# A change to a kernel

A Trainium2 kernel in raw Bass. Each change is traced through the code before it is run; then its result is given, and at the end why.

## The inputs

From the reference program:

~~~python
D_MODEL = 1024
BATCH = 1
SEQ = 256
DEPTH = 2
GRID_W = 64
CTX_LEN = 256
EPS = 1e-6
ROPE_BASE = 10000.0
QBLK = 128
HEAD_DIM = 64
SWA_HEADS = 4
SWA_KV_HEADS = 2
WINDOW = 128
DIFF_HEADS = 4
DIFF_QK_DIM = 32
DIFF_V_DIM = 64
MLA_HEADS = 4
MLA_Q_RANK = 192
MLA_KV_RANK = 128
MLA_NOPE = 64
MLA_ROPE = 32
MLA_V = 64
GDN_HEADS = 4
GDN_DK = 64
GDN_DV = 64
GDN_CONV = 5
GDN_CHUNK = 64
GDN_QKV = 2 * GDN_HEADS * GDN_DK + GDN_HEADS * GDN_DV
N_EXPERTS = 64
N_GROUPS = 8
TOPK_GROUPS = 4
TOP_K = 6
EXPERT_FF = 256
SHARED_FF = 256
ROUTED_SCALE = 2.5
MOE_BLOCK = 128
IN_SPLITS = (
    SWA_HEADS * HEAD_DIM,
    SWA_KV_HEADS * HEAD_DIM,
    SWA_KV_HEADS * HEAD_DIM,
    DIFF_HEADS * 2 * DIFF_QK_DIM,
    DIFF_HEADS * 2 * DIFF_QK_DIM,
    DIFF_HEADS * DIFF_V_DIM,
    MLA_Q_RANK,
    MLA_KV_RANK,
    MLA_ROPE,
    GDN_QKV,
    GDN_HEADS * GDN_DV,
    GDN_HEADS,
    GDN_HEADS,
    GDN_HEADS,
    GDN_HEADS,
)
IN_WIDTH = sum(IN_SPLITS)
~~~

The reference program's inputs, by name, type and shape:

~~~text
x: float32 [1, 256, 1024]
c: float32 [1, 1024]
ctx: float32 [1, 256, 1024]
c_ctx: float32 [1024]
w_ada: float32 [2, 1024, 6144]
b_ada: float32 [2, 6144]
norm1_g: float32 [2, 1024]
norm2_g: float32 [2, 1024]
w_in: float32 [2, 1024, 2672]
w_out: float32 [2, 1024, 1024]
swa_sinks: float32 [2, 4]
diff_lq1: float32 [2, 32]
diff_lk1: float32 [2, 32]
diff_lq2: float32 [2, 32]
diff_lk2: float32 [2, 32]
diff_norm_g: float32 [2, 64]
mla_q_norm_g: float32 [2, 192]
mla_kv_norm_g: float32 [2, 128]
mla_w_uq: float32 [2, 192, 384]
mla_w_ukv: float32 [2, 128, 512]
gdn_conv_w: float32 [2, 5, 768]
gdn_a_log_f: float32 [2, 4]
gdn_a_log_b: float32 [2, 4]
gdn_dt_bias_f: float32 [2, 4]
gdn_dt_bias_b: float32 [2, 4]
gdn_norm_g: float32 [2, 64]
moe_w_router: float32 [2, 1024, 64]
moe_bias: float32 [2, 64]
moe_w_gate: float32 [2, 64, 1024, 256]
moe_w_up: float32 [2, 64, 1024, 256]
moe_w_down: float32 [2, 64, 256, 1024]
shared_w_gate: float32 [2, 1024, 256]
shared_w_up: float32 [2, 1024, 256]
shared_w_down: float32 [2, 256, 1024]
final_norm_g: float32 [1024]
~~~

## The kernel

This version passes the check below. Parts that the changes do not touch are left out, as marked.

~~~python
from contextlib import ExitStack
import math
import numpy as np
import concourse.bass as bass
from concourse import mybir
from concourse.alu_op_type import AluOpType as ALU
ACT = mybir.ActivationFunctionType
AX = mybir.AxisListType
F32 = mybir.dt.float32
I32 = mybir.dt.int32
P = 128
D, KD = 1024, 1024 // P
SEQ = 256
T, NT, NLAT = 512, 4, 2
DEPTH = 2
# ... lines 16 to 20 left out
SLOT = KD * 768
# ... lines 22 to 102 left out
class Steps:
# ... lines 104 to 113 left out
    def done(self, engine, step, layer, *at, by=1):
        name = self.name(engine, step, layer)
        self.count[name] = self.count.get(name, 0) + by
        key = (engine, step, layer, *at)
        assert key not in self.seen, key
        self.seen[key] = self.count[name]
        return self.sem(name), by
    def after(self, engine, step, layer, *at):
        name = self.name(engine, step, layer)
        value = self.known[(engine, step, layer, *at)] if self.known else 1
        return self.sem(name), value
LATE = [(0, j, h) for j in range(3, 8) for h in range(2)] + [(1, j, h) for j in range(8) for h in range(2)]
def ring_chunks():
    late = [(l, 'half', 2 * j + h, 4 + k % 2) for k, (l, j, h) in enumerate(LATE)]
    first = ([(0, 'ada', j, j) for j in range(3)] + [(0, 'in', 3, 0), (0, 'in', 0, 1)] + late[:8] + [(0, 'in', 1, 0)]
             + late[8:16] + [(0, 'in', 2, 1)] + late[16:24] + [(0, 'mla', 0, 0)] + late[24:]
             + [(0, 'out', 0, 1), (0, 'out', 1, 0), (0, 'router', 0, 2), (0, 'shared', 0, 1)])
    second = [(1, 'in', 3, 0), (1, 'in', 0, 1), (1, 'in', 1, 2), (1, 'in', 2, 0), (1, 'mla', 0, 1), (1, 'out', 0, 0), (1, 'out', 1, 1),
              (1, 'router', 0, 2), (1, 'shared', 0, 0)]
# ... lines 133 to 141 left out
def build(nc, io, out, known):
    with ExitStack() as ctx:
        st = Steps(nc, ctx, known)
        done, after = st.done, st.after
        def sb(name, n, parts=P, dt=F32):
# ... lines 147 to 152 stand in the diff
        h_t = sb('h_t', KD * T)
        rows = [sb(f'rows{l}', P) for l in range(DEPTH)]
        cols = [sb(f'cols{l}', 118) for l in range(DEPTH)]
        BCW = 192 + 128 + 64 + 64 + 4 + 64 + 128 + 16
        bc = [sb(f'bc{l}', BCW) for l in range(DEPTH)]
        mod = [sb(f'mod{l}', 96) for l in range(DEPTH)]
        amp = [sb(f'amp{l}', 32) for l in range(DEPTH)]
        small = sb('small', 128)
        cond = sb('cond', KD * 32)
        flags = sb('flags', DEPTH, dt=I32)
        ARENA = 21296
        arena = sb('arena', ARENA)
        bank = [ctx.enter_context(nc.psum_tensor(f'bank{b}', [P, 512], F32)) for b in range(8)]
        def C(name):
            return cst[:, CO[name][0]:CO[name][1]]
        def area(at, *dims, parts=P, dt=None):
            n = int(np.prod(dims))
            assert at + n <= ARENA, (at, n)
            v = arena[0:parts, at:at + n]
            if dt is not None:
                v = v.bitcast(dt)
            if len(dims) == 2:
                v = v.rearrange("p (a b) -> p a b", b=dims[1])
            if len(dims) == 3:
                v = v.rearrange("p (a b c) -> p a b c", b=dims[1], c=dims[2])
            return v, at + n
        ident, ones = C('ident'), C('ones')
        xT = x_t[:].rearrange("p (c t) -> p c t", t=T)
        hT = h_t[:].rearrange("p (c t) -> p c t", t=T)
        Y = h_t[:].rearrange("p (i n) -> p i n", n=D)
# ... lines 183 to 187 left out
        DZ, at = area(0, NT, 272)
        GP, at_gdn = area(at, 6, 520)
        x_rows, _ = area(at_gdn, NT, D)
        AV, at = area(at_gdn, NT, 128)
        BV, at = area(at, NT, 256)
        QMT, at_pa = area(at, 4, T, parts=96)
        CC, _ = area(at, NT, 352)
        rstd_s, n_at = area(at, T)
        rstd_t, n_at = area(n_at, T)
        PA, at_pb = area(at_pa, NT, 384)
        QM, _ = area(at_pa, NT, 384)
        PX3, _ = area(at_pa, 3, 512)
        PB, at_qa = area(at_pb, NT, 512)
        KMT, _ = area(at_pb, 4, T, parts=96)
        DD, _ = area(at_pb, NT, 8, 64)
# ... lines 203 to 209 stand in the diff
        DSQ = ring[:, KD * 512:KD * 512 + NT * 4 * 64].rearrange("p (i n) -> p i n", n=64)
        DKT, at = area(at, 2, T)
        CV, _ = area(at, 6, T)
        PX = [PX3[:, q] for q in range(3)] + [area(at + 512, 512)[0]] + [ring[:, 2 * SLOT + 2048 + 512 * q:2 * SLOT + 2560 + 512 * q] for q in range(4)]
        CQT, at = area(at, 2, T, parts=96)
        CKT, at = area(at, T)
        KV, at = area(at, NT, 512)
# ... lines 217 to 222 stand in the diff
        RINV, at = area(at, NT, 16)
        ESINK, at = area(at, NT, 4)
        SST, at = area(at, NT, 4)
        GT, _ = area(NT * 272, NT, 768)
        at = at_gdn + 6 * T
        GQ, at = area(at, NT, 512, parts=64)
        GK, at = area(at, NT, 512, parts=64)
        at_w = at + 8 * NT * 8
        GA, at = area(ARENA - 256, NT, 8)
        GG, at = area(at, NT, 8)
        GB, at = area(at, NT, 8)
        GC, at = area(at, NT, 8)
        GN, at = area(at, NT, 8)
        GW, _ = area(at, NT * 8)
        GD, at = area(at, NT, 8)
        EG, at = area(at, NT, 8)
        EKD, at = area(at, NT, 8)
        BEG = GA
        QSQ = ring[:, 2 * SLOT:2 * SLOT + NT * 8 * 64].rearrange("p (i n) -> p i n", n=64)
        GSQ, _ = area(at_w, NT * 4, 64)
        blocks = [arena[:, q:q + 512] for q in list(range(at_gdn, at_gdn + 3072 - 511, 512)) + list(range(at_w, ARENA - 256 - 511, 512))]
        blocks += [ring[:, q:q + 512] for q in range(2 * SLOT, 3 * SLOT, 512)]
# ... lines 245 to 253 left out
        YT, _ = area(at_gdn, KD, T)
        WK, at = area(0, NT, 6)
        WS, at = area(at, NT)
        VT, at = (arena[0:NE, at:at + T], at + T)
        LST, at = (arena[0:NE, at:at + T], at + T)
        LEFT, at = area(at, 1)
        COLS = NE * (T // CAP + 1)
        KEYS, at = area(at, NE, parts=NE)
        PERM, at = area(at, NE, parts=NE)
        RANKC, at = area(at, 8, parts=NE)
        MASK, at = area(at, NT, NE)
        EID, at = area(at, NE, parts=1, dt=I32)
        CODI, at = (arena[:, at:at + COLS].bitcast(I32), at + COLS)
        TOKI, at = (arena[:, at:at + COLS].bitcast(I32), at + COLS)
        cix, at = (arena[:, at:at + 3].bitcast(I32), at + 3)
        tix, at = (arena[:, at:at + 3].bitcast(I32), at + 3)
        at_sh = at
        HR, _ = area(at_sh, NT, D)
        xg, at = area(at, 3, D)
        SH1, _ = area(at + 2 * T, 2, T)
        SH2, _ = area(at + 4 * T, 2, T)
        xgT, at = area(at, 2, D)
        sg, at = area(at, 2, FF)
        hh, at = area(at, 2, FF)
        hhT, at = area(at, 2, FF)
        extra_at, fifth_at = ARENA - SLOT, ARENA - 2 * SLOT
        assert at <= fifth_at, (at, fifth_at)
        rstd2_s, at = area(fifth_at, T)
        rstd2_t, at = area(at, T)
        LG, at = area(at, NT, 64)
        CH, at = area(at, NT, 64)
        TOP8, at = area(at, NT * 8, 8)
        GSC, at = area(at, NT, 8)
        GT8, at = area(at, NT, 8)
        GIX, at = area(at, NT, 8, dt=I32)
        GIF, at = area(at, NT, 8)
        GMK, at = area(at, NT, 8)
        OHG, at = area(at, NT * 4, 8)
        E8, at = area(at, NT, 8)
        EIX, at = area(at, NT, 8, dt=I32)
        EIF, at = area(at, NT, 8)
        OH, at = area(at, NT * 6, 64)
        OH2, at = area(at, NT * 6, 64)
        VC, at = area(at, NT, 64)
        SCORES, at = area(at, T)
        SHIFT, at = area(at, 2)
# ... lines 300 to 303 left out
        rows_at, at = area(at_sh, 12, D)
# ... lines 305 to 311 left out
        def chunk(l, kind, j=0):
            return slot(SLOT_OF[l, kind, j])
        def loaded(l, kind, j=0):
            return st.sem(f'slot{SLOT_OF[l, kind, j]}_loaded'), 48 * (TURN_OF[l, kind, j] + 1)
# ... lines 316 to 341 left out
        PIECES = [(0, 0, 384, [(PA, 0, 0, 256), (PA, 256, 256, 128)]),
# ... lines 343 to 366 left out
        def m_sem(l, name):
            return st.sem(f'{name}_{l}')
# ... lines 369 to 378 left out
        def load_rows(queue, l):
            def row(dst, n, src):
                queue.dma_start(rows[l][dst:dst + n, :], src).then_inc(*done('DMA', 'rows.all', l, dst, by=16))
# ... lines 382 to 391 left out
        def _(sp):
            def load_chunk(l, kind, j):
                before = BEFORE[l, kind, j]
                if kind == 'router':
                    sp.wait_ge(*after('DVE', 'gdn.end', l))
                elif before:
                    sp.wait_ge(*freed(*before))
                elif l > 0 and (kind, j) != ('in', 3):
                    sp.wait_ge(*after('PE', 'comb.turn', l - 1, SLOT_OF[l, kind, j] + 1))
                elif l > 0:
                    sp.wait_ge(*after('DMA', f'comb{NT - 1}.rows', 0, l - 1))
                    sp.wait_ge(m_sem(l - 1, 'down_done'), len(moe_units(l - 1)))
                v, s = chunk(l, kind, j), st.sem(f'slot{SLOT_OF[l, kind, j]}_loaded')
                def put(dst, src):
                    sp.dma_start(dst, src).then_inc(s, 16)
# ... lines 407 to 413 left out
                if kind == 'in':
                    src = io['w_in'][l].rearrange("(k p) n -> p k n", p=P)
# ... lines 416 to 439 left out
                                     'router': ('rt.logits', l, tiles(l) - 1), 'shared': ('sh.down', l, 7)}[kind])
            def load_expert(l, e, n, gu_sem, dn_sem):
# ... lines 442 to 444 left out
                sp.dma_start(gu[:, 0], w[0].rearrange("(p k) n -> p k n", k=KD)).then_inc(gu_sem, 16)
                sp.dma_start(gu[:, 1], w[1].rearrange("(p k) n -> p k n", k=KD)).then_inc(gu_sem, 16)
                sp.dma_start(dn, w[2].rearrange("(p k) n -> p k n", k=2)).then_inc(dn_sem, 16)
            def load_unit(l, u):
                unit, n0 = moe_units(l)[u], loads_of(l)[u]
                rows = [io[k][l] for k in ('moe_w_gate', 'moe_w_up', 'moe_w_down')]
                at_e = []
                for m, r in enumerate(unit):
                    n = n0 + m
                    if r < FIXED:
                        at_e.append([w[r] for w in rows])
                    else:
                        e = sp.value_load(EID[0:1, r:r + 1], min_val=0, max_val=NE - 1)
                        at_e.append([w[bass.ds(e, 1)].rearrange("o a b -> (o a) b") for w in rows])
                    gu, _ = expert_views(expert_slot(l, n))
                    if n >= SLOTS:
                        sp.wait_ge(m_sem(l, 'up_done'), unit_of(l, n - SLOTS) + 1)
                    elif n == 4:
                        sp.wait_ge(*after('DVE', 'rt.wts', l))
                    elif n > 0:
                        sp.wait_ge(*freed(l, *EXPERT_AFTER[n]))
                    else:
                        sp.wait_ge(*after('DVE', 'gdn.end', l))
                    for g in range(2):
                        sp.dma_start(gu[:, g], at_e[m][g].rearrange("(p k) n -> p k n", k=KD)).then_inc(st.sem(f'gu{n % SLOTS}_loaded'), 16)
                for m, r in enumerate(unit):
                    n = n0 + m
                    _, dn = expert_views(expert_slot(l, n))
# ... lines 473 to 478 stand in the diff
                             ).then_inc(*done('DMA', 'x.rows', 0, s, by=16))
            load_rows(sp, 0)
            for j in range(3):
# ... lines 482 to 487 stand in the diff
                    load_unit(l, u)
                n_units, rounds = len(moe_units(l)), len(more_starts(l))
                sp.wait_ge(*after('DVE', 'rt.flag', l))
                with sp.If(sp.value_load(flags[0:1, l:l + 1], min_val=0, max_val=NE * CODES) > 0):
                    with sp.Fori(0, NE) as e:
                        sp.wait_ge(m_sem(l, 'down_done'), rounds * e + n_units)
                        load_expert(l, e, 0, m_sem(l, 'more_loaded'), m_sem(l, 'more_loaded'))
                    sp.wait_ge(m_sem(l, 'down_done'), NE * rounds + n_units)
# ... lines 496 to 540 left out
        def scan_bank(l, s, d, name):
            return 4 * d + scan_order(l, d).index((s, name)) % 4
# ... lines 543 to 577 left out
        TR = ([(lambda i, h=h: PA[:, i, P * h:P * h + P], QAT[:, h], P, 64 ** -0.5)
# ... lines 579 to 584 left out
        TM = ([(lambda i, h=h: QM[:, i, 96 * h:96 * h + 96], QMT[:, h], 96, 96 ** -0.5) for h in range(4)]
# ... lines 586 to 622 left out
        def _(pe):
            def mm(o, a, b, first=True, last=True):
                return pe.matmul(o, a, b, start=first, stop=last)
            def tr(o, a):
                return pe.transpose(o, a, ident[0:a.shape[0], 0:a.shape[0]])
            def wait(*step):
                pe.wait_ge(*after(*step))
            def stay_busy(b, n):
                for _ in range(n):
                    mm(bank[b][:], ident, cst[:, 0:512])
# ... lines 633 to 637 left out
            def modulate(j, b):
# ... lines 639 to 644 left out
                last.then_inc(*done('PE', 'mod.chunk', 0, j))
            def turn_modulation(j):
                wait('DVE', 'mod.rows', 0, j)
                for m in range(6):
                    q = 2 * (6 * j + m)
                    last = mm(bank[7][:, q:q + 2], RW[:, j % 2, P * m:P * m + P], C('fold'))
                last.then_inc(*done('PE', 'mod.turn', 0, j))
            def modulate_half(k):
                lw, j, h = LATE[k]
                pe.wait_ge(*loaded(lw, 'half', 2 * j + h))
                if k >= 1:
                    wait('ACT', 'mod.rows', *LATE[k - 1])
                w = kview(chunk(lw, 'half', 2 * j + h), 384)
                for q in range(KD):
# ... lines 659 to 671 stand in the diff
            wait('DMA', 'x.rows', 0, 1)
            for c in range(KD):
                if c == 7:
                    wait('DVE', 'start.cols', 0, 0)
# ... lines 676 to 678 left out
            for l in range(DEPTH):
# ... lines 680 to 684 left out
                if l == 0:
                    for j in range(3):
                        if j >= 2:
                            wait('DVE', 'mod.rows', 0, j - 2)
                        modulate(j, 2 + 2 * (j % 2))
                        if j == 1:
                            squares_sum(0, 'norm1', T, hT)
# ... lines 692 to 704 left out
                for u in range(UNITS):
                    if u >= 4:
                        wait(evac_engine(u), 'proj.out', l, u - 4)
                    if u < 6:
# ... lines 709 to 712 left out
                        for k in range(KD):
                            if u == 0:
                                wait('ACT', 'norm1.bias', l, k)
                            last = mm(bank[u % 4][:, 0:n], w[:, k, P * u:P * u + P], hT[:, k, 0:n], k == 0, k == KD - 1)
                        last.then_inc(*done('PE', 'proj.dqkv', l, u))
                    else:
                        pi, i = divmod(u - 6, NT)
                        j, a, _, _ = PIECES[pi]
# ... lines 721 to 724 left out
                        for x, y in piece_spans(l, pi, i):
                            for k in range(KD):
                                last = mm(bank[u % 4][:, x:y], hT[:, k, P * i:P * i + P], w[:, k, a + x:a + y], k == 0, k == KD - 1)
# ... lines 728 to 748 stand in the diff
                    if 4 <= k < 8:
                        u = (24, 25, 22, 23)[k - 4]
                        wait(evac_engine(u), 'proj.out', l, u)
                    if k == 7:
                        stay_busy(3, 4 if l == 0 else 6)
# ... lines 754 to 758 left out
                    for i in range(NT):
                        last = tr(bank[(k + 4) % 8][0:r, P * i:P * i + P], src(i))
# ... lines 761 to 793 left out
                for step in range(pairs + 3):
                    for u in (2 * step, 2 * step + 1):
                        if u < 2 * pairs:
                            q, k, _ = attention_map(*unit(u))
# ... lines 798 to 825 left out
                wait('DVE', 'att.y', l, tiles(l) - 1, 1)
# ... lines 827 to 842 left out
                for s, name in PE_SCAN:
# ... lines 844 to 848 left out
                    for d in range(2):
# ... lines 850 to 859 left out
                        for h in range(4):
                            for c in range(2):
# ... lines 862 to 882 left out
                                elif name in ('sn0', 'sn1'):
# ... lines 884 to 889 left out
                                else:
                                    x, y = {'kk': (k, k), 'qk': (q, k), 'b2': ('bt', 'b'), 'b2t': ('b', 'bt'),
                                            'z1': ('b2', 'z'), 'b4': ('b2t', 'b2'), 'b4t': ('b2', 'b2t'), 'z2': ('b4', 'z'),
                                            'b8': ('b4t', 'b4'), 'z3': ('b8', 'z'), 'm': ('z', 'n'), 'mt': ('n', 'z'),
                                            'm2t': ('m', 'mt')}[name]
# ... lines 895 to 901 stand in the diff
                    if c >= 4:
                        wait(evac_engine(c), 'yt.out', l, c - 4)
                    for i in range(tiles(l)):
# ... lines 905 to 918 left out
                pe.wait_ge(*loaded(l, 'router'))
                w = kview(chunk(l, 'router')[:, 0:KD * NE], NE)
                for k in range(KD):
                    wait('ACT', 'norm2.amp', l, k)
                    strip = slice(64 * (k % 2), 64 * (k % 2) + 64)
                    last = mm(bank[4][strip, 0:n_tok], w[:, k, :], hT[:, k, 0:n_tok], k < 2, k >= KD - 2)
                last.then_inc(*done('PE', 'rt.products', l))
                for k in range(KD):
                    strip = slice(64 * (k % 2), 64 * (k % 2) + 64)
# ... lines 928 to 933 left out
                last.then_inc(*done('PE', 'rt.logits', l, tiles(l) - 1))
# ... lines 935 to 937 left out
                def shared_up(f, g, k0=0, k1=KD):
                    for k in range(k0, k1):
                        if f == g == 0:
                            wait('ACT', 'norm2.bias', l, k)
# ... lines 942 to 948 left out
                def turn_rows(i):
                    for half in range(2):
                        if i >= 2:
                            wait('ACT', 'rt.rows', l, i - 2, half)
                        for c in range(4):
                            last = tr(bank[row_bank(i, half)][:, P * c:P * c + P], hT[:, 4 * half + c, P * i:P * i + P])
                        last.then_inc(*done('PE', 'rt.rows', l, i, half))
# ... lines 956 to 963 left out
                wait('ACT', 'rt.rows', l, tiles(l) - 2, 1)
# ... lines 965 to 977 left out
                mm(bank[0][0:1, 0:NE], C('index')[0:NE], PERM).then_inc(*done('PE', 'rt.ids', l))
# ... lines 979 to 988 left out
                wait('ACT', 'rt.rows', l, tiles(l) - 1, 1)
# ... lines 990 to 1065 left out
                with pe.If(pe.value_load(flags[0:1, l:l + 1], min_val=0, max_val=NE * CODES) > 0):
# ... lines 1067 to 1070 left out
                    with pe.Fori(0, NE) as e:
                        for k in range(more):
# ... lines 1073 to 1077 left out
                            gu, _ = expert_views(expert_slot(l, 0))
# ... lines 1079 to 1092 left out
                for i in range(tiles(l)):
# ... lines 1094 to 1101 left out
                    last.then_inc(*done('PE', 'comb.turn', l, i))
# ... lines 1103 to 1106 left out
                wait('DVE', 'comb.x', l, tiles(l) - 1, KD - 1)
            stay_busy(4, 7)
            wait('DVE', 'fin.scale', 0, KD - 1)
            for i in range(NLAT):
                for half in range(2):
                    for c in range(4):
                        last = tr(bank[2 * i + half][:, P * c:P * c + P], hT[:, 4 * half + c, P * i:P * i + P])
                    last.then_inc(*done('PE', 'fin.turn', 0, i, half))
        @block.vector
        def _(dve):
            def wait(*step):
                dve.wait_ge(*after(*step))
            def copy_out(k, dst, src, factor=1.0):
                if factor == 1.0:
                    return dve.tensor_copy(dst, src)
                return dve.tensor_scalar(dst, src, factor, None, ALU.mult)
            def tt(o, a, b, op=ALU.mult):
                return dve.tensor_tensor(o, a, b, op)
            def stt(o, a, s, b, op0=ALU.mult, op1=ALU.mult):
                return dve.scalar_tensor_tensor(out=o, in0=a, scalar=s, in1=b, op0=op0, op1=op1)
            def bcast(v, *shape):
                return v.unsqueeze(len(v.shape)).broadcast_to(tuple(shape))
# ... lines 1129 to 1140 left out
            def inverse_root(l, norm, n):
                wait('ACT', norm + '.root', l)
                dve.reciprocal(v_rt[:, 0:n], v_rs[:, 0:n]).then_inc(*done('DVE', norm + '.rstd', l))
# ... lines 1144 to 1151 stand in the diff
                stt(am[:, n], md[:, 8 + 24 * n:16 + 24 * n], 1.0, bcast(cols[lw][:, 48 + 8 * n:56 + 8 * n], P, KD, 2), ALU.add, ALU.mult
                    ).then_inc(*done('DVE', 'mod.gain', lw, n))
            wait('PE', 'start.cols', 0)
            dve.tensor_copy(cols[0][:], bank[0][:, 0:118]).then_inc(*done('DVE', 'start.cols', 0, 0))
            for c in range(1, KD, 2):
                wait('PE', 'start.x', 0, c)
                dve.tensor_copy(xT[:, c], bank[(c + 1) % 8][:]).then_inc(*done('DVE', 'start.x', 0, c))
            for l in range(DEPTH):
                n_tok = P * tiles(l)
                streams = range(2) if not latent(l) else range(1)
                md = mod[l][:].rearrange("p (m g) -> p m g", g=2)
                am = amp[l][:].rearrange("p (n c g) -> p n c g", n=2, g=2)
                b = bc[l]
                if l == 0:
                    for j in range(3):
                        wait('PE', 'mod.chunk', 0, j)
                        if j >= 2:
                            wait('PE', 'mod.turn', 0, j - 2)
                        for half in range(2):
                            last = dve.tensor_copy(RW[:, j % 2, 384 * half:384 * half + 384], bank[2 + 2 * (j % 2) + half][:, 0:384])
                        last.then_inc(*done('DVE', 'mod.rows', 0, j))
# ... lines 1173 to 1175 left out
                if l == 0:
                    wait('PE', 'mod.turn', 0, 2)
                    add_bias(0, 0, 0, 18)
                    gain(0, 0)
                wait('DVE', 'mod.gain', l, 0)
                def scaled(lw, c, g):
                    q = slice(SEQ * g, SEQ * g + SEQ)
                    stt(hT[:, c, q], xT[:, c, q], mod_views(lw)[1][:, 0, c, g:g + 1], rstd_t[:, q]).then_inc(*done('DVE', 'norm1.scale', lw, c, g))
                def scaled_half(lw, g):
                    q = slice(SEQ * g, SEQ * g + SEQ)
                    wait('ACT', 'norm1.root', lw, g)
                    dve.reciprocal(rstd_t[:, q], rstd_s[:, q]).then_inc(*done('DVE', 'norm1.rstd', lw, g))
                    wait('DVE', 'norm1.rstd', lw, g)
# ... lines 1189 to 1196 left out
                wait('ACT', 'norm1.bias', l, KD - 1)
                wait('Pool', 'pad.zero', l)
                def convolve(n):
                    tap, c = divmod(n, 6)
                    src = GP[:, c].rearrange("p (g n) -> p g n", g=2)[:, :, tap:tap + 256]
# ... lines 1202 to 1210 left out
                for u in range(1, UNITS, 2):
# ... lines 1212 to 1225 left out
                    if u == 15:
                        wait('ACT', 'proj.out', l, 6)
                        wait('DVE', 'proj.out', l, 7)
                        rope(l, 'rope.a', PA[:, 0:2, :].rearrange("p i (h n) -> p i h n", n=64), 6, 64, C('cos_a'), C('sin_a'),
                             tA[:, 0:768], tB[:, 0:768])
                    if u == 17:
# ... lines 1232 to 1234 left out
                        rope(l, 'rope.b', PB[:, 0:2, :].rearrange("p i (h n) -> p i h n", n=32), 16, 32, C('cos_b'), C('sin_b'),
# ... lines 1236 to 1238 left out
                        wait('PE', 'gt.unit', l, n)
                        dve.tensor_copy(GT[:, n // 2, 512:768], bank[7][:, 0:256]).then_inc(*done('DVE', 'gt.out', l, n))
                if l == 0:
# ... lines 1242 to 1252 stand in the diff
                wait('ACT', 'proj.out', l, 22)
                wait('DVE', 'proj.out', l, 23)
                rope(l, 'rope.k', CC[:, 0:2, 320:352].rearrange("p i (h n) -> p i h n", n=32), 1, 32, C('cos_b'), C('sin_b'),
                     tA[:, 0:64], tB[:, 0:64])
                wait('DVE', 'lat.rstd', l)
                for i in range(NT):
                    for q, (a_, n_) in enumerate(((0, 192), (192, 128))):
# ... lines 1260 to 1262 left out
                for k in range(1, len(TR), 2):
                    _, dst, r, f = TR[k]
# ... lines 1265 to 1276 left out
                for k in range(1, len(TM), 2):
                    _, dst, r, f = TM[k]
# ... lines 1279 to 1283 left out
                wait('DMA', 'bc.all', l, 'gdn_dt_bias_b')
# ... lines 1285 to 1291 left out
                for step in range(pairs + 4):
                    for u in (2 * step, 2 * step + 1):
# ... lines 1294 to 1298 left out
                        src = bank[u % 4][:, 0:n_keys]
                        if m >= 4:
                            dve.tensor_reduce(NEGM[:, i, m:m + 1], src, AX.X, ALU.max, negate=True).then_inc(*done('DVE', 'att.max', l, u))
                        else:
# ... lines 1303 to 1308 left out
                            else:
                                dve.tensor_reduce(RINV[:, i, m:m + 1], src, AX.X, ALU.max).then_inc(*done('DVE', 'att.rowmax', l, u))
# ... lines 1311 to 1319 left out
                            dve.tensor_copy(PXT[:, t % 4, 0:n], bank[4 + t % 2][:, 0:n]).then_inc(*done('DVE', 'att.pt', l, t))
# ... lines 1321 to 1334 left out
                        tt(GA, ga, per_tile(b[:, 652:660]), ALU.add).then_inc(*done('DVE', 'gate.a', l))
                        wait('DVE', 'gate.a', l)
                        dve.tensor_scalar(GN, GA, -1.0, None, ALU.mult).then_inc(*done('DVE', 'gate.n', l))
                        wait('DVE', 'gate.n', l)
                        tt(GN, GN, GA, ALU.min).then_inc(*done('DVE', 'gate.min', l))
                    if step == 3:
                        wait('ACT', 'gate.beta', l)
                        dve.tensor_scalar(GB, GB, 1.0, None, ALU.add).then_inc(*done('DVE', 'gate.b1', l))
# ... lines 1343 to 1348 left out
                        stt(GG, GA, -1.0, per_tile(NEXP)).then_inc(*done('DVE', 'gate.g', l))
                        wait('DVE', 'gate.beta', l)
                        dve.tensor_scalar(GN, GB, -1.0, None, ALU.mult).then_inc(*done('DVE', 'gate.nb', l))
                        wait('ACT', 'lam.exp', l)
                        stt(lamt[:, 4:5], lamt[:, 3:4], -lam_init, lamt[:, 2:3], ALU.add, ALU.subtract).then_inc(*done('DVE', 'lam.neg', l))
                        dve.tensor_scalar(b[:, 320:384], b[:, 320:384], 1.0 - lam_init, None, ALU.mult).then_inc(*done('DVE', 'lam.gain', l))
# ... lines 1355 to 1357 left out
                        dve.tensor_reduce(GW[:, a], QSQ[:, a, :], AX.X, ALU.add).then_inc(*done('DVE', 'qk.ss', l, step - 8))
# ... lines 1359 to 1363 left out
                        dve.tensor_scalar(gw3[:, :, 0:4], gw3[:, :, 0:4], 64 ** -0.5, None, ALU.mult).then_inc(*done('DVE', 'qk.qscale', l))
# ... lines 1365 to 1390 left out
                    dve.tensor_reduce(GNS[:, 0:4 * nt], DSQ[:, 0:4 * nt, :], AX.X, ALU.add).then_inc(*done('DVE', 'dif.ss', l))
                def diff_norm():
# ... lines 1393 to 1398 left out
                    wait('DVE', 'lam.gain', l)
                    tt(yd, yd, b[:, 320:384].unsqueeze(1).unsqueeze(1).broadcast_to((P, nt, 4, 64))).then_inc(*done('DVE', 'dif.gain', l))
                wait('PE', 'gc.unit', l)
                dve.tensor_copy(GC, bank[0][:, 0:32].rearrange("p (i n) -> p i n", n=8)).then_inc(*done('DVE', 'gc.out', l))
# ... lines 1403 to 1410 left out
                    dve.tensor_copy(GK[:, n // 2, :], bank[turn_bank(n)][0:64, :]).then_inc(*done('DVE', 'gq.out', l, n))
                heads = lambda v: v.rearrange("p (h n) -> p h n", h=4)
                for s, name in DVE_SCAN:
# ... lines 1414 to 1417 left out
                    for d in range(2):
# ... lines 1419 to 1455 left out
                        elif name in ('z', 'imt'):
                            src = 'bt' if name == 'z' else 'mt'
                            wait('ACT', 'scan.' + src, l, s, d)
# ... lines 1459 to 1486 left out
                        elif name in ('sdec0', 'sdec1'):
# ... lines 1488 to 1496 left out
                            last = tt(heads(w['stmp']), heads(state(w, 2 * s + n)), bcast(EGL[half_of(n, d)][:, i, 4 * d:4 * d + 4], *over))
                        elif name in ('s0', 's1'):
                            n = int(name[-1])
                            wait('PE', 'scan.sn' + name[-1], l, s, d)
                            if (s, n) == (0, 0):
                                last = dve.tensor_copy(state(w, 1), o('sn0')[:, 0:256])
                            else:
# ... lines 1504 to 1509 stand in the diff
                wait('ACT', 'gout.root', l)
                dve.reciprocal(GNS[:, 0:4 * nt], GNS[:, 0:4 * nt]).then_inc(*done('DVE', 'gout.rstd', l))
                wait('DVE', 'gout.rstd', l)
# ... lines 1513 to 1515 left out
                tt(yg, yg, b[:, 384:448].unsqueeze(1).unsqueeze(1).broadcast_to((P, nt, 4, 64))).then_inc(*done('DVE', 'gout.gain', l))
                wait('DVE', 'gout.gain', l)
# ... lines 1518 to 1521 left out
                    dve.tensor_copy(YT[:, c, 0:n_tok], bank[c % 4][:, 0:n_tok]).then_inc(*done('DVE', 'yt.out', l, c))
                for m in range(KD):
                    wait('PE', 'out.unit', l, m)
                    for g in reversed(streams):
                        q = slice(SEQ * g, SEQ * g + SEQ)
                        stt(xT[:, m, q], bank[4 + m % 4][:, q], md[:, 16 + m, g:g + 1], xT[:, m, q], ALU.mult, ALU.add
# ... lines 1528 to 1533 left out
                dve.tensor_copy(SHIFT, bank[5][:, 0:2]).then_inc(*done('DVE', 'rt.scaled', l))
# ... lines 1535 to 1572 left out
                dve.tensor_copy(GIF[:, 0:nt], GIX[:, 0:nt]).then_inc(*done('DVE', 'rt.gfloat', l))
# ... lines 1574 to 1583 left out
                dve.tensor_scalar(GMK[:, 0:nt], GMK[:, 0:nt], -1.0, 1e30, ALU.add, ALU.mult).then_inc(*done('DVE', 'rt.gbig', l))
# ... lines 1585 to 1596 left out
                dve.tensor_copy(EIF[:, 0:nt], EIX[:, 0:nt]).then_inc(*done('DVE', 'rt.efloat', l))
# ... lines 1598 to 1603 left out
                tt(OH2[:, 0:6 * nt], OH[:, 0:6 * nt], bcast(C('codes')[:, 0:6 * nt], P, 6 * nt, NE)).then_inc(*done('DVE', 'rt.coded', l))
# ... lines 1605 to 1609 left out
                dve.tensor_scalar(MASK[:, 0:nt], VC[:, 0:nt], 0.0, None, ALU.is_gt).then_inc(*done('DVE', 'rt.mask', l))
# ... lines 1611 to 1614 left out
                dve.tensor_copy(RANKC[:, 1:2], bank[0][0:NE, NE:NE + 1]).then_inc(*done('DVE', 'rt.keys', l))
                wait('DVE', 'rt.keys', l)
                dve.tensor_scalar(KEYS, KEYS, RANKC[:, 0:1], None, ALU.is_gt).then_inc(*done('DVE', 'rt.above', l))
                wait('DVE', 'rt.above', l)
                dve.tensor_reduce(RANKC[:, 2:3], KEYS, AX.X, ALU.add).then_inc(*done('DVE', 'rt.rank', l))
                wait('DVE', 'rt.rank', l)
                dve.tensor_scalar(PERM, C('experts')[0:NE], RANKC[:, 2:3], None, ALU.is_equal).then_inc(*done('DVE', 'rt.perm', l))
# ... lines 1622 to 1626 left out
                dve.tensor_scalar(LEFT[0:NE], RANKC[:, 4:5], 0.0, None, ALU.max).then_inc(*done('DVE', 'rt.left', l))
                wait('PE', 'rt.vt', l)
                dve.tensor_copy(VT[:, 0:n_tok], bank[1][0:NE, 0:n_tok]).then_inc(*done('DVE', 'rt.vtout', l))
                wait('DVE', 'rt.vtout', l)
                wait('PE', 'rt.ids', l)
                dve.tensor_copy(EID, bank[0][0:1, 0:NE]).then_inc(*done('DVE', 'rt.ids', l))
# ... lines 1633 to 1704 left out
                def weigh(i):
                    wait('DMA', f'comb{i}.rows', 0, l)
# ... lines 1707 to 1712 left out
                def add_rows(i):
                    wait('PE', 'comb.turn', l, i)
# ... lines 1715 to 1723 left out
                if not latent(l):
                    wait('PE', 'comb.turn', l, nt - 1)
# ... lines 1726 to 1728 left out
            for c in range(KD):
                stt(hT[:, c, 0:SEQ], xT[:, c, 0:SEQ], cols[0][:, 64 + c:65 + c], rstd2_t[:, 0:SEQ]).then_inc(*done('DVE', 'fin.scale', 0, c))
            for i in range(NLAT):
                wait('PE', 'fin.turn', 0, i, 0)
                dve.tensor_copy(HR[:, i, 0:512], bank[2 * i][:]).then_inc(*done('DVE', 'fin.rows', 0, i, 0))
        @block.scalar
        def _(act):
            def wait(*step):
                act.wait_ge(*after(*step))
# ... lines 1738 to 1745 left out
            def root(l, norm, n, dst):
                wait('PE', norm + '.sum', l)
                func(dst[:, 0:n], bank[6][:, 0:n], ACT.Sqrt, bias=eps, scale=1.0 / D).then_inc(*done('ACT', norm + '.root', l))
# ... lines 1749 to 1752 left out
            def half_root(l, g):
                wait('PE', 'norm1.sum', l, 2 * g + 1)
                q = slice(SEQ * g, SEQ * g + SEQ)
                func(rstd_s[:, q], bank[2][:, q], ACT.Sqrt, bias=eps, scale=1.0 / D).then_inc(*done('ACT', 'norm1.root', l, g))
            wait('DVE', 'start.cols', 0, 0)
            wait('Pool', 'start.cond', 0)
            func(SC[:, :, 0:2], cols[0][:, 72:88].rearrange("p (g k) -> p k g", g=2), ACT.Silu).then_inc(*done('ACT', 'start.sc', 0))
# ... lines 1760 to 1762 left out
            for l in range(DEPTH):
                n_tok, nt = P * tiles(l), tiles(l)
                streams = range(2) if not latent(l) else range(1)
                md = mod[l][:].rearrange("p (m g) -> p m g", g=2)
# ... lines 1767 to 1774 left out
                for n in range(2 * KD):
# ... lines 1776 to 1778 left out
                    last = func(hT[:, c, q], hT[:, c, q], ACT.Identity, bias=md[:, c, g:g + 1])
                    if g == 1:
                        last.then_inc(*done('ACT', 'norm1.bias', l, c))
                wait('Pool', 'pad.zero', l)
                wait('DVE', 'norm1.scale', l, KD - 1, 1)
                for u in range(UNITS):
# ... lines 1785 to 1793 left out
                            last = copy_out(GP[:, u].rearrange("p (g n) -> p g n", g=2)[:, 0:g, 2:258],
                                            bank[u % 4][:, 0:SEQ * g].rearrange("p (g n) -> p g n", g=g))
                        last.then_inc(*done('ACT', 'proj.out', l, u))
# ... lines 1797 to 1806 stand in the diff
                            func(CV[:, c], CV[:, c], ACT.Silu).then_inc(*done('ACT', 'conv.silu', l, c))
                    if u >= 18 and u % 2 == 0:
                        n = u - 18
# ... lines 1810 to 1813 left out
                for i in range(NT):
                    for q, (a_, n_) in enumerate(((0, 192), (192, 128))):
# ... lines 1816 to 1819 left out
                func(SST[:, :, 2], SST[:, :, 0], ACT.Sqrt, bias=eps, scale=1.0 / 192)
                func(SST[:, :, 3], SST[:, :, 1], ACT.Sqrt, bias=eps, scale=1.0 / 128).then_inc(*done('ACT', 'lat.root', l))
                for k in range(0, len(TR), 2):
                    _, dst, r, f = TR[k]
# ... lines 1824 to 1832 left out
                for k in range(0, len(TM), 2):
                    _, dst, r, f = TM[k]
# ... lines 1835 to 1840 left out
                for step in range(pairs + 2):
# ... lines 1842 to 1848 left out
                    for u in (2 * step, 2 * step + 1):
# ... lines 1850 to 1858 left out
                        src = PX[u % 8] if m < 4 and i < NLAT else bank[u % 4][:, 0:n]
# ... lines 1860 to 1862 left out
                    if step == 2:
# ... lines 1864 to 1870 left out
                        func(GG, GG, ACT.Ln, bias=one).then_inc(*done('ACT', 'gate.ln', l))
# ... lines 1872 to 1875 left out
                    if step == 10:
                        wait('DVE', 'qk.ss', l, 1)
                        func(GW, GW, ACT.Sqrt, bias=eps).then_inc(*done('ACT', 'qk.root', l))
# ... lines 1879 to 1890 left out
                for s, name in ACT_SCAN:
# ... lines 1892 to 1895 left out
                    if (s, name) == (3, 'dec'):
                        wait('DVE', 'dif.ss', l)
                        func(GNS[:, 0:4 * nt], GNS[:, 0:4 * nt], ACT.Sqrt, bias=eps, scale=1.0 / 64).then_inc(*done('ACT', 'dif.root', l))
# ... lines 1899 to 1921 left out
                func(GNS[:, 0:4 * nt], GNS[:, 0:4 * nt], ACT.Sqrt, bias=eps, scale=1.0 / 64).then_inc(*done('ACT', 'gout.root', l))
# ... lines 1923 to 1934 left out
                def shift(c):
# ... lines 1936 to 1939 left out
                    last.then_inc(*done('ACT', 'norm2.bias', l, c))
# ... lines 1941 to 1945 left out
                for i in range(nt):
                    for half in range(2):
                        wait('PE', 'rt.rows', l, i, half)
                        copy_out(HR[:, i, 512 * half:512 * half + 512], bank[row_bank(i, half)][:]).then_inc(*done('ACT', 'rt.rows', l, i, half))
                    wait('ACT', 'rt.rows', l, i, 1)
                    act.dma_start(h2_rows[P * i:P * i + P, :], HR[:, i, :]).then_inc(*done('DMA', f'h2row{i % 2}.out', l, i, by=16))
# ... lines 1952 to 1981 left out
                def weigh_first(i):
                    wait('DMA', f'comb{i}.rows', 0, l)
                    if i >= 2:
                        wait('PE', 'comb.turn', l, i - 2)
                    copy_out(YC[:, i % 2, :], YR[i][:, 0, :], WK[:, i, 0:1]).then_inc(*done('ACT', 'rt.first', l, i))
                y_k = y_rows.rearrange("(t e) n -> t e n", e=8)
                for i in range(nt):
# ... lines 1989 to 1991 left out
                    act.dma_start(YR[i], y_k[P * i:P * i + P, 0:TOPK, :]).then_inc(*done('DMA', f'comb{i}.rows', 0, l, by=16))
# ... lines 1993 to 2007 left out
            wait('DVE', 'comb.x', DEPTH - 1, NLAT - 1, KD - 1)
            wait('PE', 'fin.sum', 0, 1)
            func(rstd2_s[:, 0:SEQ], bank[2][:, 0:SEQ], ACT.Sqrt, bias=eps, scale=1.0 / D).then_inc(*done('ACT', 'fin.root', 0))
            for i in range(NLAT):
                wait('PE', 'fin.turn', 0, i, 1)
                copy_out(HR[:, i, 512:1024], bank[2 * i + 1][:]).then_inc(*done('ACT', 'fin.rows', 0, i, 1))
                wait('ACT', 'fin.rows', 0, i, 1)
                wait('DVE', 'fin.rows', 0, i, 0)
                act.dma_start(out[0, P * i:P * i + P, :], HR[:, i, :]).then_inc(*done('DMA', 'result.out', 0, i, by=16))
            wait('DMA', 'result.out', 0, NLAT - 1)
        @block.gpsimd
        def _(pool):
            def wait(*step):
                pool.wait_ge(*after(*step))
            def tt(o, a, b, op=ALU.mult):
                return pool.tensor_tensor(o, a, b, op)
            def load_vectors(l):
                q = 0
                for name in ('mla_q_norm_g', 'mla_kv_norm_g', 'diff_norm_g', 'gdn_norm_g', 'swa_sinks', 'moe_bias',
                             'diff_lq1', 'diff_lq2', 'diff_lk1', 'diff_lk2',
                             'gdn_a_log_f', 'gdn_a_log_b', 'gdn_dt_bias_f', 'gdn_dt_bias_b'):
                    src = io[name][l:l + 1, :]
                    n = src.shape[1]
                    pool.dma_start(bc[l][:, q:q + n], io[name][l].partition_broadcast(P)
                                 ).then_inc(*done('DMA', 'bc.all', l, name, by=16))
# ... lines 2033 to 2040 left out
            for l in range(DEPTH):
                n_tok = P * tiles(l)
                if l > 0:
                    wait('DVE', 'comb.x', l - 1, NT - 1, KD - 1)
                    pool.memset(GP, 0.0).then_inc(*done('Pool', 'pad.zero', l))
# ... lines 2046 to 2051 stand in the diff
                                 ).then_inc(*done('Pool', 'kf.rope', l))
                wait('DVE', 'qk.qscale', l)
                qk = GT[:, :, 0:512].rearrange("p i (h n) -> p i h n", n=64)
                tt(qk, qk, GW.rearrange("p (i h) -> p i h", h=8).unsqueeze(3).broadcast_to((P, NT, 8, 64))).then_inc(*done('Pool', 'kf.norm', l))
# ... lines 2056 to 2058 left out
                for s, name in POOL_SCAN:
                    for d in range(2):
# ... lines 2061 to 2067 left out
                        if name == 'cum':
# ... lines 2069 to 2072 left out
                            last = tt(heads(w['cum']), C('le_c' if d == 0 else 'ge_c').unsqueeze(1).broadcast_to((P, 4, 64)),
# ... lines 2074 to 2110 left out
                wait('DMA', 'h2row0.out', l, tiles(l) - 2)
                wait('DMA', 'h2row1.out', l, tiles(l) - 1)
# ... lines 2113 to 2171 left out
def program(nc, arrays, known):
    io = {n: nc.dram_tensor('in_' + n, a.shape, F32, kind="ExternalInput").ap() for n, a in arrays.items()}
# ... lines 2174 to 2185 left out
~~~

## The check

Each version is built for the chip and then run in the instruction-level simulator with its race detector on. The run must end, and the outputs must be finite and agree with the reference within bounds. A version can fail by a data race, a semaphore race, a deadlock, NaN or inf, wrong values, a read of memory that it has not written, or a refusal by the build. The simulator fills memory that was never written with NaN and refuses most reads of bytes that still belong to an earlier tile.

## Change 1, to the kernel above

~~~diff
--- before.py
+++ after.py
@@ -147,6 +147,7 @@
             return ctx.enter_context(nc.sbuf_tensor(name, [parts, n], dt))
         h2_rows = nc.dram_tensor('h2_rows', (T, D), F32).ap()
         y_rows = nc.dram_tensor('y_rows', (CODES, D), F32).ap()
+        mod_rows = nc.dram_tensor('mod_rows', (DEPTH * P, 6 * D), F32).ap()
         cst = sb('cst', NC)
         ring = sb('ring', RING * SLOT)
         x_t = sb('x_t', KD * T)
@@ -203,7 +204,6 @@
         QAT, at = area(at_qa, 2, T)
         KAT, at = area(at, T)
         RW, _ = area(at + T, 2, 768)
-        RWH, _ = area(at + T, 4, 384)
         DQT, at = area(at, 2, T)
         tA, t_at = area(at_qa, 1024)
         tB, t_at = area(t_at, 1024)
@@ -217,6 +217,11 @@
         at_kf = at
         KF, at = area(at_kf, NT * 4, 96)
         PXT, _ = area(at_kf, 4, 512)
+        RWH, _ = area(at_kf, 4, 384)
+        MOD_FROM = (18, 0)
+        MOD_COLS = (96, 0)
+        MODR = [ring[0:2 * (48 - m0), SLOT + 4096 + 512 * q:SLOT + 4608 + 512 * q].rearrange("p (s n) -> p s n", n=P)
+                for q, m0 in enumerate(MOD_FROM)]
         SM, at = area(at, 512)
         NEGM, at = area(at, NT, 16)
         SUMS, at = area(at, NT, 16)
@@ -473,6 +478,14 @@
                     if n >= SLOTS:
                         sp.wait_ge(m_sem(l, 'down_done'), unit_of(l, n - SLOTS) + 1)
                     sp.dma_start(dn, at_e[m][2].rearrange("(p k) n -> p k n", k=2)).then_inc(st.sem(f'dn{n % SLOTS}_loaded'), 16)
+            def load_modulation():
+                for k in range(len(LATE) - 4, len(LATE)):
+                    sp.wait_ge(*after('DMA', f'modrow{k % 4}.out', 0, k))
+                for lw in range(DEPTH):
+                    n = 48 - MOD_FROM[lw]
+                    src = mod_rows[P * lw:P * lw + P].rearrange("(s r) (m n) -> r m s n", r=32, n=P)
+                    for g in range(2):
+                        sp.dma_start(MODR[lw][g * n:g * n + n], src[g, MOD_FROM[lw]:48]).then_inc(*done('DMA', 'modturn.rows', 0, lw, g, by=16))
             sp.dma_start(cst[:], io['cst']).then_inc(*done('DMA', 'cst.all', 0, by=16))
             for s, name in enumerate(('x', 'ctx')):
                 sp.dma_start(x_rows[:, 2 * s:2 * s + 2, :], io[name][0].rearrange("(i p) n -> p i n", p=P)
@@ -482,6 +495,8 @@
                 load_chunk(0, 'ada', j)
             for l in range(DEPTH):
                 for lw, kind, j, _ in ring_chunks()[l][3 if l == 0 else 0:]:
+                    if (lw, kind) == (0, 'router'):
+                        load_modulation()
                     load_chunk(lw, kind, j)
                 sp.wait_ge(*after('DVE', 'rt.ids', l))
                 for u in range(len(moe_units(l))):
@@ -659,13 +674,12 @@
                     rows4 = slice(32 * (q % 4), 32 * (q % 4) + 32)
                     last = mm(bank[4][rows4, 0:384], SC[:, q, :], w[:, q, :], q < 4, q >= 4)
                 last.then_inc(*done('PE', 'mod.half', lw, j, h))
-            def turn_half(k):
-                lw, j, h = LATE[k]
-                wait('ACT', 'mod.rows', lw, j, h)
-                for m in range(3):
-                    q = 112 * lw + 2 * (6 * j + 3 * h + m)
-                    last = mm(bank[6][:, q:q + 2], RWH[:, k % 4, P * m:P * m + P], C('fold'))
-                last.then_inc(*done('PE', 'mod.turn', lw, j, h))
+            def turn_late(lw):
+                wait('DMA', 'modturn.rows', 0, DEPTH - 1, 1)
+                n, o = 2 * (48 - MOD_FROM[lw]), bank[scan_bank(0, 3, 1, 'sn0')]
+                for strip in range(4):
+                    last = mm(o[:, MOD_COLS[lw]:MOD_COLS[lw] + n], MODR[lw][:, strip, :], ident[0:n, 0:n], strip == 0, strip == 3)
+                last.then_inc(*done('PE', 'mod.late', lw))
             wait('DMA', 'cst.all', 0)
             wait('DMA', 'rows.all', 0, 88)
             tr(bank[0][:, 0:118], rows[0][0:118, :]).then_inc(*done('PE', 'start.cols', 0))
@@ -728,21 +742,20 @@
                         last.then_inc(*done('PE', 'proj.unit', l, pi, i))
                     if l == 0:
                         modulate_half(u)
-                        if u >= 1:
-                            turn_half(u - 1)
                     if 16 <= u < 24:
                         turn_gdn(u - 16)
                 if l == 0:
-                    turn_half(len(LATE) - 1)
                     wait('DMA', 'rows.all', 1, 88)
                     tr(bank[6][:, 384:502], rows[1][0:118, :]).then_inc(*done('PE', 'start.cols', 1))
                 for k, (src, _, r, _) in enumerate(TR):
                     if k == 0:
                         wait('DVE', 'rope.a.sum', l)
+                        if l == 0:
+                            wait('ACT', 'mod.rows', *LATE[-1])
                     if k == 1:
                         wait('ACT', 'gt.out', l, 6)
                     if k == 2 and l == 0:
-                        wait('DVE', 'mod.bias', 1, 1)
+                        wait('DVE', 'start.cols', 0, 1)
                     if k == 3:
                         wait('DVE', 'rope.b.sum', l)
                         wait('DVE', 'gt.out', l, 7)
@@ -895,7 +908,10 @@
                                     x, y = (v if not isinstance(v, str) else w[v][a, b] for v in (x, y))
                                     last = mm(o[a, b], x, y)
                         last.then_inc(*done('PE', 'scan.' + name, l, s, d))
-                stay_busy(scan_bank(l, 3, 0, 'sn0'), 9 if l == 0 else 7)
+                if l == 0:
+                    for lw in range(DEPTH):
+                        turn_late(lw)
+                stay_busy(scan_bank(l, 3, 0, 'sn0'), 6 if l == 0 else 7)
                 wait('DVE', 'gdn.end', l)
                 wait('DVE', 'dif.gain', l)
                 for c in range(KD):
@@ -1144,8 +1160,12 @@
                 wait('DVE', norm + '.rstd', l)
             def add_bias(lw, part, m0, m1):
                 md = mod_views(lw)[0]
-                tt(md[:, m0:m1], bank[7 if part == 0 else 6][:, 112 * lw + 2 * m0:112 * lw + 2 * m1].rearrange("p (m g) -> p m g", g=2),
-                   bcast(cols[lw][:, m0:m1], P, m1 - m0, 2), ALU.add).then_inc(*done('DVE', 'mod.bias', lw, part))
+                if part == 0:
+                    src = bank[7][:, 2 * m0:2 * m1].rearrange("p (m g) -> p m g", g=2)
+                else:
+                    wait('PE', 'mod.late', lw)
+                    src = bank[scan_bank(0, 3, 1, 'sn0')][:, MOD_COLS[lw]:MOD_COLS[lw] + 2 * (m1 - m0)].rearrange("p (g m) -> p m g", g=2)
+                tt(md[:, m0:m1], src, bcast(cols[lw][:, m0:m1], P, m1 - m0, 2), ALU.add).then_inc(*done('DVE', 'mod.bias', lw, part))
                 wait('DVE', 'mod.bias', lw, part)
             def gain(lw, n):
                 md, am = mod_views(lw)
@@ -1242,11 +1262,6 @@
                     wait('PE', 'start.cols', 1)
                     dve.tensor_copy(cols[1][:], bank[6][:, 384:502]).then_inc(*done('DVE', 'start.cols', 0, 1))
                     wait('DVE', 'start.cols', 0, 1)
-                    add_bias(0, 1, 18, 48)
-                    gain(0, 1)
-                    add_bias(1, 1, 0, 48)
-                    gain(1, 0)
-                    gain(1, 1)
                 wait('ACT', 'lat.root', l)
                 dve.reciprocal(SST[:, :, 2:4], SST[:, :, 2:4]).then_inc(*done('DVE', 'lat.rstd', l))
                 wait('DVE', 'rope.b.sum', l)
@@ -1504,6 +1519,12 @@
                                 wait('DVE', 'scan.sdec' + name[-1], l, s, d)
                                 last = tt(state(w, 2 * s + n + 1), o('sn' + name[-1])[:, 0:256], w['stmp'], ALU.add)
                         last.then_inc(*done(*step))
+                if l == 0:
+                    add_bias(0, 1, 18, 48)
+                    gain(0, 1)
+                    add_bias(1, 1, 0, 48)
+                    gain(1, 0)
+                    gain(1, 1)
                 yg = Y[:, 0:nt, 768:1024].rearrange("p i (h n) -> p i h n", n=64)
                 wait('ACT', 'gout.sq', l)
                 dve.tensor_reduce(GNS[:, 0:4 * nt], GSQ[:, 0:4 * nt, :], AX.X, ALU.add).then_inc(*done('DVE', 'gout.ss', l))
@@ -1797,10 +1818,12 @@
                     if l == 0:
                         wait('PE', 'mod.half', *LATE[u])
                         if u >= 4:
-                            wait('PE', 'mod.turn', *LATE[u - 4])
-                        else:
-                            wait('PE', 'mod.turn', 0, 2)
+                            wait('DMA', f'modrow{u % 4}.out', 0, u - 4)
                         copy_out(RWH[:, u % 4, :], bank[4][:, 0:384]).then_inc(*done('ACT', 'mod.rows', *LATE[u]))
+                        lw, j, h = LATE[u]
+                        wait('ACT', 'mod.rows', *LATE[u])
+                        act.dma_start(mod_rows[P * lw:P * lw + P, 768 * j + 384 * h:768 * j + 384 * h + 384], RWH[:, u % 4, :]
+                                      ).then_inc(*done('DMA', f'modrow{u % 4}.out', 0, u, by=16))
                     if u == 14:
                         for c in range(6):
                             wait('DVE', 'conv.tap', l, 4, c)
@@ -2046,6 +2069,9 @@
                 for v in range(4, 8):
                     wait(evac_engine(v), 'up.out', l, v)
                 wait('DVE', 'rope.k.sum', l)
+                if l == 0:
+                    for k in range(len(LATE) - 4, len(LATE)):
+                        wait('DMA', f'modrow{k % 4}.out', 0, k)
                 kf = KF.rearrange("p (i h) n -> p i h n", h=4)
                 pool.tensor_copy(KF[:, :, 0:64], KV.rearrange("p i (h n) -> p (i h) n", n=128)[:, :, 0:64]).then_inc(*done('Pool', 'kf.own', l))
                 pool.tensor_copy(kf[:, :, :, 64:96], CC[:, :, 320:352].unsqueeze(2).broadcast_to((P, NT, 4, 32))
~~~

### Trace

1. The diff, hunk by hunk.
   - New DRAM tensor `mod_rows`, 256 x 6144.
   - `RWH` leaves the arena place it shared with `RW` and goes to `at_kf`, shared with `KF` and `PXT`. `MODR` is two ring views in slot 1 at `SLOT + 4096` and `SLOT + 4608`.
   - SP gains `load_modulation`, with four waits `modrow0..3.out` and four DMAs on `modturn.rows`, called before the layer 0 router chunk.
   - PE: `turn_half` is replaced by `turn_late`, which writes the bank of `scan_bank(0, 3, 1, 'sn0')`. The `TR` waits change. `turn_late` runs after the scan, and `stay_busy` drops from 9 to 6.
   - DVE: `add_bias` reads the new bank for part 1, and the late bias and gain calls move after the scan.
   - ACT: each `RWH` slot is sent to `mod_rows`.
   - Pool: four waits before `KF` is written.

2. Arena place of `RWH`. `DZ` ends at 1088, `GP` at 4208, `QMT` at 7792, `PA` at 9328, `PB` at 11376, `QAT` at 12400, `KAT` at 12912, `DQT` at 13936, `DKT` at 14960, `CQT` at 15984, `CKT` at 16496, `KV` at 18544. So `at_kf` is 18544 and `RWH` is 18544 to 20080, the size of `KF`. Does `CV`, live in the same loop, reach it? `CV` is 14960 to 18032, so it does not. `tA` and `tB` end at 13424. `SM` starts at 20080. The old wait on `mod.turn` 0, 2 guarded `RW` at 13424, which no longer overlaps.

3. `RWH` slots. `LATE` has 10 + 16 = 26 entries. At u = 0 ACT copies bank 4, waits for its own `mod.rows` and starts a DMA that adds 16 to `modrow0.out`. At u = 4 it waits for 16 there before rewriting slot 0. At u = 13 it waits for entry 9 on `modrow1.out`, value 48. At u = 25 it waits for entry 21, value 96. One transfer per semaphore is in flight. Skills require the full count of 16, and that is what is waited for.

4. Can `KF` overwrite a slot still being sent? Pool waits for entries 22 to 25 before `pool.tensor_copy(KF[:, :, 0:64], ...)`: values 96, 96, 112 and 112, the last on each semaphore. Earlier entries are covered by the counts. `PXT` reuses `KF` bytes after that.

5. DRAM layout. Column `768 * j + 384 * h` for layer 0 starts at j = 3, column 2304 = 18 * 128, so `MOD_FROM[0]` is 18. Layer 1 covers all 48 blocks. `"(s r) (m n) -> r m s n"` with r = 32 picks rows 32s + g. The reads are [30, 4, 128] and [48, 4, 128], and the destinations are partitions 0-29, 30-59 and 0-47, 48-95. Everything read was written by an ACT DMA, and SP waits for the final counts first.

6. Ring place. Slot 1 at that time holds `(0, 'out', 0, 1)`. Does that chunk reach column 4096? `DSQ` starts at `KD * 512` in slot 0 beside the other output half, which fixes a half at 4096 columns. The earlier `'in', 2` chunk in slot 1 was freed before SP loaded the output half (`sp.wait_ge(*freed(*before))`), and SP is past that wait. `shared` comes into slot 1 later; the `freed` table is mostly left out, but its predecessor is the output half, used by PE after `turn_late`.

7. Could SP, PE and DVE wait in a ring? The router load waits for `gdn.end`, which needs `add_bias`, which needs `mod.late`, which needs `modturn.rows`. `load_modulation` is issued before that router wait and needs only ACT transfers from the projection loop. No cycle. The four DMAs count 16, 32, 48, 64, and PE waits for the last key, 64.

8. Bank 4 and bank 6. The removed `turn_half` held PE behind ACT's copy of bank 4; `wait('ACT', 'mod.rows', *LATE[-1])` at k = 0 restores it, since `TR` 0 writes bank 4. At k = 2, bank 6 was last read by the copy to `cols[1]`, and `wait('DVE', 'start.cols', 0, 1)` covers that.

9. `turn_late` arithmetic. The stationary operand is [60, 128] or [96, 128] and the moving one is `ident[0:n, 0:n]`, so the output is [128, 60] at columns 96-155 or [128, 96] at 0-95. The four strips add with `start` at strip 0. The second layer's start clears the bits of the whole bank; the Trainium skill's PSUM page says the data stays, and the layer 0 group is already finished, so its sums survive. The column order is (g m), and `"p (g m) -> p m g"` matches.

10. Is that bank free of scan readers? `DVE_SCAN` step `s0` reads `sn0` and waits per d. The list behind `scan_order` and the PE waits are left out, so this cannot be closed completely. The old code wrote the d = 0 counterpart at the same point, which makes the d = 1 bank likely but not certain to be free.

11. Late users of the moved values. The output gate `md[:, 16 + m]` and layer 1's `mod.gain` wait both come later on DVE. The `stay_busy` bank has d = 0, among 0-3, while `turn_late` has one of 4-7, so those do not meet.

12. Now the read of the late bank. PE issues, back to back:
   `for lw in range(DEPTH): turn_late(lw)`.
   `turn_late(0)` ends with an increment of `mod.late` for layer 0. `turn_late(1)` waits only for `modturn.rows` 64, already satisfied, and writes four matmuls into the same bank at columns 0-95. DVE's `add_bias(0, 1, 18, 48)` runs `wait('PE', 'mod.late', lw)` with lw = 0 and then reads columns 96-155 of that bank through `tt`. Does any wait hold DVE until layer 1's matmuls are done? The layer 1 wait stands in `add_bias(1, 1, 0, 48)`, after the first read. Does any wait hold PE until DVE has read? `turn_late` has no DVE wait; the next is `wait('DVE', 'gdn.end', l)`, after both calls. The two accesses are unordered.

13. The columns are disjoint, but the Trainium skill's page "PSUM — Partial Sum Buffer" states that a TensorE write and a VectorE read of one bank and quadrant collide even at disjoint columns. All four quadrants are written and read here. The removed code did not have this: the `cols[1]` wait came after every late turn. Elsewhere PE waits before reusing a bank, as at `if c == 7: wait('DVE', 'start.cols', 0, 0)`.

14. Weighing. Layout, counts, ring and arena places and liveness close. The standing fault is layer 0's bias read of a bank that PE is still free to write for layer 1. It needs no particular data, though DVE's scan tail may make actual overlap in time rare, and a detector that looks only at bytes would miss it. The forecast is a PSUM bank conflict reported as a data race.

Verdict before the run: it fails with a data race (chance of passing: 32 in 100).

### Result

The version failed with a data race.

~~~text
PsumBankConflict: PSUM bank conflict (core 0): DVE READ(bank7) and the earlier PE WRITE(bank7) both use PSUM bank 7, partitions 0-31, and nothing orders them: the earlier instruction is PE instruction #2625 and engine DVE is only synchronized with PE instructions through #2621.
Prior Instruction I-6262 :  PE Matmult out=[dt.float32@bank7_set:[[512, 128], [1, 96]]] in=[dt.float32@cst_set:[[2653, 96], [1, 96]], dt.float32@ring_set+11136:[[18432, 96], [1, 128]]] start_tensor_calc=False stop_tensor_calc=True tile_size=(128, 128) tile_position=(0, 0)  update:S[PE_mod_1]++1
Current Instruction I-14473 : DVE TensorTensor wait:S[PE_mod_0]>=17 out=[dt.float32@mod0_set+36:[[96, 128], [1, 60]]] in=[dt.float32@bank7_set+96:[[512, 128], [1, 30], [30, 2]], dt.float32@cols0_set+18:[[118, 128], [1, 30], [0, 2]]] op=AluOpType.add  update:S[DVE_mod_0]++1
~~~

## Trying a fix

Step 12 found this: I-14473, behind only `PE_mod_0` >= 17, reads bank7 from column 96 against I-6262, which increments `PE_mod_1`. DVE's first read must await layer 1's last matmul; waiting in `add_bias` needs no wait of PE for DVE between the two turns.

~~~diff
--- before.py
+++ after.py
@@ -1164,5 +1164,5 @@
                     src = bank[7][:, 2 * m0:2 * m1].rearrange("p (m g) -> p m g", g=2)
                 else:
-                    wait('PE', 'mod.late', lw)
+                    wait('PE', 'mod.late', DEPTH - 1)
                     src = bank[scan_bank(0, 3, 1, 'sn0')][:, MOD_COLS[lw]:MOD_COLS[lw] + 2 * (m1 - m0)].rearrange("p (g m) -> p m g", g=2)
                 tt(md[:, m0:m1], src, bcast(cols[lw][:, m0:m1], P, m1 - m0, 2), ALU.add).then_inc(*done('DVE', 'mod.bias', lw, part))
~~~

PE's matmuls complete in program order, so layer 1's increment covers both late turns before either bias read. `turn_late` waits for no DVE step, so no cycle arises; the next named wait, `gdn.end`, comes after both reads. No count or space total changes. The remaining risk is a later fault hidden by the stop: wrong modulation values, or a left-out reader of the moved gains. The layout recount makes a pass likely. Chance of passing: 86 in 100.

The patched version passed the check.

The pass confirms that waiting for `DEPTH - 1` orders both late turns before either bias read; it was not run on a chip. The patch cures the fault: it removes the possible overlap of layer 0's bias with layer 1's four matmuls and keeps the rest of the change. The forecast's "comes after both reads" rests on left-out lines, since the increment of `gdn.end` is not printed.

## Why change 1 failed

The rule goes by bank and quadrant, in the message and in the Trainium skill's PSUM page. Before the change, `turn_half` wrote bank 6 and DVE waited `wait('PE', 'start.cols', 1)`, whose increment PE issues after every late turn. One wait for the last turn suffices because matmuls complete in program order. On a chip an overlap in time raises `PSUM_COLLISION`, and the colliding read mostly returns wrong data; the version was not run there.

The trace in hindsight. The forecast was right. Steps 12 and 13 decided it and hold. Step 6 inferred the 4096-column half and rested on an unprinted `freed` table; step 10 rested on the left-out scan lists. The patched version keeps that bank and ring place, so the simulator raises nothing against either; the chip is not run. Step 14's remark that overlap may be rare is a guess. The trace named no second fault, and the run of the patched version showed none.

To carry over. When two of TensorE, ScalarE and VectorE access one PSUM bank and share a quadrant of it, check that each such pair of accesses is ordered, in either direction: here the reader can wait for the last PE write, or PE can wait for the read before it writes again. Disjoint columns do not separate the two accesses.
